# A change to a kernel

A Trainium2 kernel in raw Bass. Each change is traced through the code before it is run; then its result is given, and at the end why.

## The inputs

From the reference program:

~~~python
D_MODEL = 1024
BATCH = 1
SEQ = 512
DEPTH = 2
PLE_DIM = 256
RET_HEADS = 4
RET_DK = 128
RET_DV = 128
RET_CHUNK = 128
POOL_WINDOWS = (2, 4, 8, 16)
POOL_GROUP = 128
POOL_WIDTH = len(POOL_WINDOWS) * POOL_GROUP
AB_IN = RET_HEADS * (2 * RET_DK + 2 * RET_DV) + POOL_WIDTH
AB_MIX = RET_HEADS * RET_DV + POOL_WIDTH
C_HEADS = 16
C_HEAD_DIM = 64
C_Q_RANK = 256
C_KV_RANK = 256
IDX_HEADS = 8
IDX_DIM = 64
IDX_TOPK_MAX = 256
Q_BLOCK = 128
C_IN = C_Q_RANK + C_KV_RANK + IDX_HEADS * IDX_DIM + IDX_DIM + IDX_HEADS
N_GROUPS = 4
EXPERTS_PER_GROUP = 8
N_EXPERTS = N_GROUPS * EXPERTS_PER_GROUP
TOPK_IN_GROUP = 2
EXPERT_FF = 512
MOE_BLOCK = 128
ALPHA = (2.0 * DEPTH) ** 0.25
BETA = (8.0 * DEPTH) ** -0.25
LN_EPS = 1e-5
N_EVEN = (DEPTH + 1) // 2
N_ODD = DEPTH // 2
kernel_name = "hybrid_retention_pool_dsa_hmoe"
~~~

The reference program's inputs, by name, type and shape:

~~~text
x: float32 [1, 512, 1024]
p: float32 [2, 1, 512, 256]
ab_w_in: float32 [1, 1024, 2560]
ret_gn_g: float32 [1, 512]
pool_w: float32 [1, 4, 128, 128]
pool_scale: float32 [1, 512]
ab_w_out: float32 [1, 1024, 1024]
c_w_in: float32 [1, 1024, 1096]
c_q_norm: float32 [1, 256]
c_kv_norm: float32 [1, 256]
c_w_uq: float32 [1, 256, 1024]
c_w_uk: float32 [1, 256, 16, 64]
c_w_uv: float32 [1, 256, 16, 64]
c_w_out: float32 [1, 1024, 1024]
ln1_g: float32 [2, 1024]
ln1_b: float32 [2, 1024]
ln2_g: float32 [2, 1024]
ln2_b: float32 [2, 1024]
moe_w_group: float32 [2, 1024, 4]
moe_b_group: float32 [2, 4]
moe_w_expert: float32 [2, 1024, 32]
moe_b_expert: float32 [2, 32]
moe_w_gu: float32 [2, 32, 1024, 1024]
moe_w_down: float32 [2, 32, 512, 1024]
ple_w_gate: float32 [2, 1024, 1024]
ple_w_proj: float32 [2, 256, 1024]
~~~

## The kernel

This version passes the check below. Parts that the changes do not touch are left out, as marked.

~~~python
from contextlib import ExitStack
import concourse.bass as bass
from concourse import mybir
F32 = mybir.dt.float32
BF16 = mybir.dt.bfloat16
U32 = mybir.dt.uint32
I32 = mybir.dt.int32
ALU = mybir.AluOpType
ACT = mybir.ActivationFunctionType
AX = mybir.AxisListType
P = 128
SEQ = 512
D = 1024
T = SEQ // P
KD = D // P
NB = 512
# ... lines 17 to 20 left out
AH, HD = 16, 64
RANK = 256
IH = 8
# ... lines 24 to 36 left out
def build(nc, A, out):
    ctx = ExitStack()
    ctx.enter_context(nc.allow_non_contiguous_dma(reason="small vectors to one feature per partition"))
    with ctx:
# ... lines 41 to 61 left out
        def three(ap, b):
            return ap.rearrange("p (a b) -> p a b", b=b)
# ... lines 64 to 86 left out
        PS = ctx.enter_context(nc.psum_tensor("PS", [P, 8, NB], F32))
# ... lines 88 to 90 left out
        class Jobs:
# ... lines 92 to 95 left out
            def wait_full(self, eng, j):
                eng.wait_ge(self.full, j + 1)
            def wait_emptied(self, eng, j):
                o = self.owners[j]
                eng.wait_ge(self.emptied[o], self.owners[:j + 1].count(o))
            def wait_all_emptied(self, eng):
                for o, s in self.emptied.items():
                    eng.wait_ge(s, self.owners.count(o))
            def sem_of(self, j):
                return self.emptied[self.owners[j]]
        class Own:
            def __init__(self, eng, name):
                self.eng, self.sem, self.n = eng, sem(name), 0
            def done(self, ins):
                self.n += 1
                ins.then_inc(self.sem, 1)
                self.eng.wait_ge(self.sem, self.n)
# ... lines 113 to 115 left out
            def wait(self):
                self.eng.wait_ge(self.sem, self.n)
        class Turn:
# ... lines 119 to 126 left out
            def act(self, act, t):
                act.wait_ge(self.full, t + 1)
                act.activation(XT[:, 0:4, t * P:(t + 1) * P], three(PS[:, self.bank(t), :], P), ACT.Copy)\
# ... lines 130 to 134 left out
            def wait(self, eng, t):
                eng.wait_ge(self.by_act, t + 1)
                eng.wait_ge(self.by_dve, t + 1)
        class TurnByAct(Turn):
            def act(self, act, t):
                act.wait_ge(self.full, t + 1)
                for u in range(2):
                    act.activation(XT[:, 4 * u:4 * u + 4, t * P:(t + 1) * P], three(PS[:, self.bank(t) + u, :], P),
                                   ACT.Copy).then_inc(self.by_act, 1)
            def wait(self, eng, t):
                eng.wait_ge(self.by_act, 2 * (t + 1))
# ... lines 146 to 149 left out
        class Norm:
# ... lines 151 to 155 left out
            def dve_tile(self, dve, own, t):
# ... lines 157 to 159 left out
                own.mark(dve.scalar_tensor_tensor(X[:, t, :], X[:, t, :], mv[:, t, 0:1], ln_g[:, :],
                                                  ALU.subtract, ALU.mult))
                dve.wait_ge(self.std, t + 1)
                own.done(dve.reciprocal(rstd[:, t:t + 1], rstd[:, 8 + t:9 + t]))
                dve.scalar_tensor_tensor(X[:, t, :], X[:, t, :], rstd[:, t:t + 1], ln_b[:, :],
                                         ALU.mult, ALU.add).then_inc(self.done, 1)
# ... lines 166 to 169 left out
        def load_ln(eng, g, b, s):
            eng.dma_start(ln_g[:, :], g.partition_broadcast(P)).then_inc(s, 16)
            eng.dma_start(ln_b[:, :], b.partition_broadcast(P)).then_inc(s, 16)
# ... lines 173 to 178 left out
        def load_gu(eng, l, q, e, halves=(0, 1)):
            for u in halves:
# ... lines 181 to 183 left out
                eng.dma_start(dst, src).then_inc(gu_in[l][q][u], 16)
        def load_dn(eng, l, q, e):
            src = A["moe_w_down"][l][bass.ds(e, 1)]
            eng.dma_start(pair[q][1][:, :].rearrange("p (e k n) -> p e k n", e=1, k=FF // P),
                          src.rearrange("e (k p) n -> p e k n", p=P)).then_inc(dn_in[l][q], 16)
        def load_last_gu(eng, l):
            for u, w in enumerate((w3, w4)):
                eng.dma_start(three(w[:, :], D), rows(A["moe_w_gu"][l, NE - 1, u * NB:(u + 1) * NB, :], D))\
                   .then_inc(last_in[0][l], 16)
        def load_last_dn(eng, l):
            eng.dma_start(three(XT[:, :, :].rearrange("p k s -> p (k s)"), D), rows(A["moe_w_down"][l, NE - 1], D))\
# ... lines 195 to 221 left out
        with nc.Block() as block:
# ... lines 223 to 244 left out
            def _(act):
# ... lines 246 to 256 left out
                for j in range(PROJ):
# ... lines 258 to 262 left out
                    act.activation(dst, PS[:, j % 8, :], ACT.Silu if c == 3 else ACT.Copy)\
                       .then_inc(pj.sem_of(j), 1)
            @block.vector
            def _(dve):
# ... lines 267 to 269 left out
                def pool_group(g):
# ... lines 271 to 276 left out
                    own.done(dve.tensor_tensor(src[:, 0:WMAX], src[:, 0:WMAX], EDGE[:, g, :], ALU.mult))
                    own.done(dve.scalar_tensor_tensor(UT[:, g, :], src, 1.0 / WINDOWS[g], UT[:, g, :],
                                                      ALU.mult, ALU.subtract))
# ... lines 280 to 322 left out
        s_o = sem("s_o")
# ... lines 324 to 328 left out
        with nc.Block() as block:
# ... lines 330 to 336 left out
            def _(pe):
# ... lines 338 to 348 left out
                for h in range(RH + 2):
# ... lines 350 to 355 left out
                    if 1 <= h <= RH:
# ... lines 357 to 363 left out
                        m.then_inc(s_o, 1)
# ... lines 365 to 370 left out
            def _(dve):
                own = Own(dve, "own_ret")
                dve.wait_ge(s_dec, 16)
                for h in range(RH + 1):
                    if h < RH:
                        for kb in range(T):
                            dve.wait_ge(s_score, 4 * h + (kb + 1 if kb < 2 else 4))
                            if h >= 2 and kb == 0:
                                dve.wait_ge(s_o, h - 1)
                            dve.tensor_tensor(ST[h % 2][kb], SB[kb], DEC[:, h, 0:SEQ - kb * P], ALU.mult)\
                               .then_inc(s_st, 1)
                    if h >= 1:
                        g = h - 1
                        hs = slice(g * P, (g + 1) * P)
                        dve.wait_ge(s_o, g + 1)
# ... lines 386 to 392 left out
                        own.done(dve.reciprocal(rstd[:, g * T:(g + 1) * T], rstd[:, g * T:(g + 1) * T]))
                        for t in range(T):
                            i = g * T + t
                            own.mark(dve.tensor_scalar(RN[:, t, hs], PS[:, g, t * P:(t + 1) * P], mv[:, i, 0:1],
                                                       rstd[:, i:i + 1], ALU.subtract, ALU.mult))
                        own.wait()
                        dve.tensor_tensor(RN[:, :, hs], RN[:, :, hs], SG[:, :, hs], ALU.mult).then_inc(s_rn, 1)
            @block.scalar
            def _(act):
                act.wait_ge(s_const, 80)
                act.wait_ge(s_gain, 32)
                for j, (kind, i) in enumerate(LAST):
                    mt.wait_full(act, j)
                    k = i if kind == "turn" else 4 + i
                    act.activation(MT[:, k, :], PS[:, 7, :], ACT.Copy, scale=gains[:, k:k + 1])\
# ... lines 408 to 463 left out
        def out_projection(l, mixed, w_halves, w_sems, load_first, then_load):
# ... lines 465 to 470 left out
            with nc.Block() as block:
# ... lines 472 to 498 left out
                def _(dve):
                    own = Own(dve, f"{n}_own")
                    dve.wait_ge(s_ln, 64 * l + 32)
                    for t in range(T):
                        for c in range(2):
                            sums.wait_full(dve, 2 * t + c)
                            xs = X[:, t, c * NB:(c + 1) * NB]
                            dve.scalar_tensor_tensor(xs, xs, ALPHA, PS[:, 2 * t + c, :], ALU.mult, ALU.add)\
# ... lines 507 to 551 left out
        def route(l):
# ... lines 553 to 556 left out
            with nc.Block() as block:
# ... lines 558 to 586 left out
                def _(dve):
# ... lines 588 to 601 left out
                    dve.tensor_scalar(R["ngmax"], R["gtop"][:, :, 0], -1.0, None, ALU.mult).then_inc(s_gmax, 1)
# ... lines 603 to 608 left out
                    own.done(dve.tensor_tensor(R["chosen"], R["EL"],
                                               over_columns(R["ohg"].rearrange("p t g -> p (t g)"), EPG), ALU.mult))
# ... lines 611 to 622 left out
                    for j in range(2):
                        own.mark(dve.scalar_tensor_tensor(ef[:, j, :], gf, float(EPG), ef[:, j, :],
                                                          ALU.mult, ALU.add))
# ... lines 626 to 634 left out
                    for k in range(2):
                        own.mark(dve.scalar_tensor_tensor(VALUES[:, :, k * NE:(k + 1) * NE],
                                                          over_columns(entry[:, :, k], NE), float(NOWHERE), OH,
                                                          ALU.subtract, ALU.mult))
                    dve.wait_ge(s_rank, 1)
                    for j in range(2):
                        own.mark(dve.tensor_tensor(R["rank"][:, j * T:(j + 1) * T, :], OH[:, j * T:(j + 1) * T, :], RK,
                                                   ALU.mult))
# ... lines 643 to 647 left out
                    own.mark(dve.reciprocal(R["gw"], R["gsum"]))
                    dve.wait_ge(s_ex, 1)
                    own.done(dve.tensor_scalar(R["ex1"], R["ex"], 1.0, None, ALU.add))
                    own.done(dve.reciprocal(R["ex1"], R["ex1"]))
                    own.done(dve.tensor_tensor(R["gate"][:, 0, :], R["ex1"], R["gw"], ALU.mult))
                    own.done(dve.tensor_tensor(R["gate"][:, 1, :], R["ex"], R["gate"][:, 0, :], ALU.mult))
                    gates = R["gate"].rearrange("p j t -> p (j t)")
                    own.done(dve.tensor_tensor(VALUES[:, :, 2 * NE:3 * NE], over_columns(gates, NE), OH, ALU.mult))
# ... lines 656 to 658 left out
                    own.mark(dve.scalar_tensor_tensor(R["rows"], MP[:, 0:2 * NE], 2.0,
                                                      half_col[:, 1:2].broadcast_to([P, 2 * NE]), ALU.mult, ALU.add))
# ... lines 661 to 672 left out
        def wait_alone(eng, semaphore, value, tick):
            eng.wait_ge(semaphore, value)
            eng.sem_inc(tick, 1)
# ... lines 676 to 692 left out
        def gate_up(pe, q, gu, half):
            for k in range(half * KD // 2, (half + 1) * KD // 2):
# ... lines 695 to 709 left out
        def copy_gathered(act, q):
            return act.activation(xeT[q].rearrange("p (u c) s -> p c u s", u=2),
                                  PS[:, q, :].rearrange("p (c u s) -> p c u s", c=4, u=2), ACT.Copy)
        def silu(act, q):
            return act.activation(sa, PS[:, 2 + q, 0:FF // 2], ACT.Silu)
        def times_up(dve, q):
            return dve.tensor_tensor(ga, sa, PS[:, 2 + q, FF // 2:FF], ALU.mult)
# ... lines 717 to 719 left out
        def list_further(dve, own, s_place):
            ef = R["ef"]
            own.done(dve.scalar_tensor_tensor(three(R["place_f"], T), ef, float(TABLE), R["pos"],
                                              ALU.mult, ALU.add))
# ... lines 724 to 730 left out
            own.done(dve.tensor_tensor(R["keys"], R["flags"], R["more_key"], ALU.mult))
# ... lines 732 to 734 left out
            own.done(dve.tensor_scalar(R["top"], R["top"], -1.0, float(NE * TABLE), ALU.mult, ALU.add))
            own.done(dve.tensor_copy(R["start_i"], R["top"]))
            own.done(dve.tensor_scalar(R["expert_i"], R["start_i"], 9, None, ALU.arith_shift_right))
        def experts(l, then_load):
# ... lines 739 to 757 left out
            with nc.Block() as block:
# ... lines 759 to 814 left out
                def _(pe):
                    def one(q, i, first=False):
# ... lines 817 to 820 left out
                        for half, done in enumerate((s_gu_half, s_gu)):
                            if a is None:
                                pe.wait_ge(last_in[0][l], 32)
                            else:
                                pe.wait_ge(gu_in[l][a][half], 16 * loads + 16)
                            gate_up(pe, q, last_gu if a is None else gu_of[a], half).then_inc(done[q], 1)
# ... lines 827 to 845 left out
                def _(act):
                    def one(q, i, first=False):
# ... lines 848 to 852 left out
                        elif not first:
# ... lines 854 to 858 left out
                        act.activation(ys[q], PS[:, 6 + q, :], ACT.Copy,
# ... lines 860 to 869 left out
                def _(dve):
                    def one(q, i, first=False):
# ... lines 872 to 876 left out
                        elif not first:
# ... lines 878 to 889 left out
        def further_passes(l):
# ... lines 891 to 895 left out
            def run(eng, body, tick):
                count = eng.value_load(R["n_more_i"], min_val=0, max_val=MORE)
                with eng.If(count > 0):
                    with eng.Fori(0, count) as i:
                        body(i)
                        wait_alone(eng, s["scat"], 16 * i + 16, tick)
            with nc.Block() as block:
# ... lines 903 to 918 left out
                def _(dve):
                    def body(i):
                        dve.wait_ge(s["meta"], 32 * i + 32)
                        dve.scalar_tensor_tensor(take1[1], meta1[:, 0:1], 2.0, half_col[:, 0:1], ALU.mult, ALU.add)\
                           .then_inc(s["idx"], 1)
                        dve.scalar_tensor_tensor(put1[1], meta1[:, 1:2], 2.0, half_col[:, 0:1], ALU.mult, ALU.add)\
# ... lines 925 to 954 left out
                def _(act):
                    def body(i):
# ... lines 957 to 962 left out
                        act.activation(ys[1], PS[:, 7, :], ACT.Copy, scale=meta1[:, 2:3]).then_inc(s["y"], 1)
# ... lines 964 to 970 left out
        def load_injection(eng, l, s_wp):
            eng.dma_start(three(pair[1][1][:, 0:2 * D], D), rows(A["ple_w_proj"][l], D)).then_inc(s_wp, 16)
            eng.dma_start(PTOK, A["p"][l, 0].rearrange("(t p) c -> p t c", p=P)).then_inc(s_wp, 16)
        def injection(l, s_wg, s_wp, loads, after_tile, turn_after):
# ... lines 975 to 986 left out
            with nc.Block() as block:
                @block.sync
                def _(sp):
                    for t in range(T):
                        for j, Y in enumerate((Y0, Y1)):
# ... lines 992 to 1054 left out
                def _(act):
                    fetch_sqrt(act)
                    def keep(units):
                        for u in units:
                            act.wait_ge(s_pw, u + 1)
                            act.activation(PWP[:, u, :], PS[:, 2 + u % 6, :], ACT.Copy).then_inc(s_pwc, 1)
                    act.wait_ge(s_pt, 1)
                    act.activation(PTR[:, 0, :], PS[:, 2, :], ACT.Copy).then_inc(s_ptc, 1)
# ... lines 1063 to 1088 left out
                def _(dve):
# ... lines 1090 to 1093 left out
                    for t in range(T + 2):
                        if t < T:
                            dve.wait_ge(s_y[t], 32)
                            own.done(dve.scalar_tensor_tensor(X[:, t, :], X[:, t, :], ALPHA, Y0[:, t, :],
                                                              ALU.mult, ALU.add))
# ... lines 1099 to 1104 left out
                        if t >= 2:
                            for c in range(2):
                                u = 2 * (t - 2) + c
                                dve.wait_ge(s_sig, u + 1)
                                own.done(dve.tensor_tensor(sig[u % 4], sig[u % 4], PWP[:, u, :], ALU.mult))
# ... lines 1110 to 1113 left out
        WKI = three(w4[:, 0:KD * (HD + IH)], HD + IH)
        WIT = w4[HD:HD + IH, 1088:1600]
# ... lines 1116 to 1128 left out
        SEL = list(range(1, T))
        width = [(t + 1) * P for t in range(T)]
        at = {1: 0, 2: 256, 3: 640}
        IS = {t: w3[:, at[t]:at[t] + width[t]] for t in SEL}
        WK = {t: slim[1][:, at[t]:at[t] + width[t]] for t in SEL}
# ... lines 1134 to 1143 left out
        def load_indexer_weights(sp):
            sp.dma_start(WKI, rows(A["c_w_in"][0, :, D:D + HD + IH], HD + IH)).then_inc(s_ki, 16)
            sp.dma_start(gains[:, 8:10], A["c_q_norm"][0].rearrange("(k p) -> p k", p=P)).then_inc(s_cgain, 16)
            sp.dma_start(gains[:, 10:12], A["c_kv_norm"][0].rearrange("(k p) -> p k", p=P)).then_inc(s_cgain, 16)
        def latents():
# ... lines 1149 to 1157 left out
            units = [(t, h) for h in range(IH) for t in SEL]
            per_chunk = 2 * len(SEL)
            with nc.Block() as block:
# ... lines 1161 to 1165 left out
                def _(pe):
# ... lines 1167 to 1171 left out
                    def scores(c):
                        pe.wait_ge(s_qic, c + 1)
                        for i in range(per_chunk * c, per_chunk * (c + 1)):
                            t, h = units[i]
                            if i >= 2:
                                pe.wait_ge(s_relu, i - 1)
                            pe.matmul(PS[:, 6 + i % 2, 0:width[t]], QI[:, h // 2, t * P:(t + 1) * P],
                                      KI[:, h % 2, 0:width[t]], start=True, stop=True).then_inc(s_is, 1)
                    pe.wait_ge(s_ki, 16)
                    for k in range(KD):
                        m = pe.matmul(PS[0:HD + IH, 4, :], WKI[:, k, :], XT[:, k, :], start=(k == 0),
# ... lines 1183 to 1187 left out
                    for t in range(T):
                        m = pe.transpose(PS[:, 5, t * IH:(t + 1) * IH], WIT[:, t * P:(t + 1) * P],
                                         ident[HD:HD + IH, HD:HD + IH])
# ... lines 1191 to 1206 left out
                    pe.wait_ge(s_relu, len(units))
# ... lines 1208 to 1216 left out
                    for j in range(24):
# ... lines 1218 to 1221 left out
                        for k in range(2):
                            if j < 8:
                                lhsT, rhs = UQ[:, k, j * P:(j + 1) * P], CT[:, k, :]
                            elif j < 16:
# ... lines 1226 to 1232 left out
                def _(act):
                    def copy_queries(c):
                        act.wait_ge(s_qi, c + 1)
                        act.activation(QI[:, c, :], PS[:, c, :], ACT.Copy).then_inc(s_qic, 1)
                    def rectify(c):
                        for i in range(per_chunk * c, per_chunk * (c + 1)):
                            t, h = units[i]
# ... lines 1240 to 1242 left out
                            act.activation(relu[i % 2][:, 0:width[t]], PS[:, 6 + i % 2, 0:width[t]], ACT.Relu)\
                               .then_inc(s_relu, 1)
                    act.wait_ge(s_key, 1)
                    for u in range(2):
                        act.activation(KI[u * HD:(u + 1) * HD, u, :], PS[0:HD, 4, :], ACT.Copy)\
                           .then_inc(s_keyc, 1)
                    act.activation(WIT, PS[HD:HD + IH, 4, :], ACT.Copy).then_inc(s_wtc, 1)
                    copy_queries(0)
                    act.wait_ge(s_wi, 1)
                    act.activation(WI, three(PS[:, 5, 0:T * IH], IH), ACT.Copy).then_inc(s_wic, 1)
# ... lines 1253 to 1259 left out
                    for t in range(T):
# ... lines 1261 to 1273 left out
                        for u in range(2):
                            act.activation(CQ[:, t, u * RANK:(u + 1) * RANK], PS[:, t, u * RANK:(u + 1) * RANK],
                                           ACT.Copy, scale=sq[:, 8 + 2 * t + u:9 + 2 * t + u]).then_inc(s_cq, 1)
                    act.wait_ge(s_cgain, 32)
                    for c in range(4):
                        act.wait_ge(s_ct, c + 1)
                        act.activation(CT[:, c, :], PS[:, 4 + c, :], ACT.Copy, scale=gains[:, 8 + c:9 + c])\
                           .then_inc(s_ctc, 1)
                    for j in range(24):
                        up.wait_full(act, j)
                        src = PS[:, j % 8, :]
                        if j < 8:
                            act.activation(QH[0:HD, 0, j, :], src[0:HD, :], ACT.Copy, scale=HD ** -0.5)
                            act.activation(QH[HD:P, 1, j, :], src[HD:P, :], ACT.Copy, scale=HD ** -0.5)\
                               .then_inc(up.sem_of(0), 1)
                        elif j < 16:
                            act.activation(KH[:, j - 8, :], src, ACT.Copy).then_inc(up.sem_of(0), 1)
                        else:
                            t, c = (j - 16) // 2, j % 2
                            act.activation(VH[:, t, c * NB:(c + 1) * NB], src, ACT.Copy).then_inc(up.sem_of(0), 1)
                @block.vector
                def _(dve):
                    own = Own(dve, f"{n}_own")
                    dve.wait_ge(s_wic, 1)
                    for i, (t, h) in enumerate(units):
                        dve.wait_ge(s_relu, i + 1)
                        r, w = relu[i % 2][:, 0:width[t]], WI[:, t, h:h + 1]
                        if h == 0:
                            dve.tensor_scalar(IS[t], r, w, None, ALU.mult).then_inc(s_acc, 1)
                        else:
                            dve.wait_ge(s_acc, i - len(SEL) + 1)
                            dve.scalar_tensor_tensor(IS[t], r, w, IS[t], ALU.mult, ALU.add).then_inc(s_acc, 1)
                    dve.wait_ge(s_dist, 16)
                    dve.wait_ge(s_mask, len(SEL))
                    inverse_after = [TOPK // 64 * (t + 1) for t in range(T)]
                    last = {}
                    def step(t, ins):
                        own.mark(ins)
                        last[t] = own.n
                    for r in range(TOPK // 8):
                        cur = IS if r == 0 else WK
                        for t in SEL:
                            if r > 0:
                                dve.wait_ge(own.sem, last[t])
                            step(t, dve.max(m8[t], cur[t]))
                        for t in SEL:
                            dve.wait_ge(own.sem, last[t])
                            step(t, dve.match_replace(WK[t], m8[t], cur[t], LOWEST))
                        if r in inverse_after:
                            t = inverse_after.index(r)
                            inv = sq[:, 8 + 2 * t:10 + 2 * t]
                            dve.wait_ge(s_rms, t + 1)
                            dve.reciprocal(inv, inv).then_inc(s_inv, 1)
                    for t in SEL:
                        dve.wait_ge(own.sem, last[t])
                        step(t, dve.tensor_tensor(IS[t], IS[t], WK[t], ALU.is_equal))
                    for t in SEL:
                        dve.wait_ge(own.sem, last[t])
                        own.mark(dve.scalar_tensor_tensor(IS[t], IS[t], BIG, DIST[:, SEQ - width[t]:SEQ],
                                                          ALU.mult, ALU.add))
                    own.wait()
                @block.gpsimd
                def _(pool):
                    pool.memset(KI[HD:P, 0, :], 0.0).then_inc(s_half, 1)
                    pool.wait_ge(s_half, 1)
                    pool.memset(KI[0:HD, 1, :], 0.0).then_inc(s_half, 1)
                    pool.wait_ge(s_half, 2)
                    for n_, t in enumerate(SEL):
                        pool.wait_ge(s_acc, len(units) - len(SEL) + n_ + 1)
                        d = IS[t][:, t * P:(t + 1) * P]
                        pool.affine_select(out=d, in_=d, compare_op=ALU.is_ge, fill=LOWEST, base=0,
                                           pattern=[[-1, P]], channel_multiplier=1).then_inc(s_mask, 1)
                        pool.wait_ge(s_mask, n_ + 1)
                    pool.wait_ge(s_full, T)
                    pool.memset(QH[HD:P, 0, :, :], 0.0).then_inc(s_half, 1)
                    pool.wait_ge(s_half, 3)
                    pool.memset(QH[0:HD, 1, :, :], 0.0).then_inc(s_half, 1)
                    pool.wait_ge(s_half, 4)
            Stages.end()
        DMASK = {t: IS[t] for t in SEL}
        DMASK[0] = DIST[:, SEQ - P:SEQ]
        LGS = 8
        LG = [w3[:, 1536 + b * NB:2048 + b * NB] for b in range(5)] + [w1[:, b * NB:(b + 1) * NB] for b in range(3)]
        PTS = [w2[:, b * NB:(b + 1) * NB] for b in range(4)]
        nmax = w2[:, 2048:2112]
        rsum = w2[:, 2112:2176]
        rden = w2[:, 2176:2240]
# ... lines 1361 to 1378 stand in the diff
                    for i in range(0, N + LAG_V, 2):
                        for j in (i, i + 1):
                            if j < N:
                                t, h = units[j]
                                if j >= 2:
                                    pe.wait_ge(s_l, j - 1)
                                pe.matmul(PS[:, j % 2, 0:width[t]], QH[:, h % 2, h // 2, t * P:(t + 1) * P],
                                          KH[:, h // 2, 0:width[t]], start=True, stop=True).then_inc(s_s, 1)
                            j -= LAG_T
                            if 0 <= j < N:
                                t, h = units[j]
                                pe.wait_ge(s_n[j % 2], j // 2 + 1)
                                if j >= 2:
                                    pe.wait_ge(s_ptc, j - 1)
                                for kb in range(t + 1):
                                    m = pe.transpose(PS[:, 2 + j % 2, kb * P:(kb + 1) * P],
                                                     LG[j % LGS][:, kb * P:(kb + 1) * P], ident[:, :])
                                m.then_inc(s_pt, 1)
                        j = i - LAG_V
# ... lines 1398 to 1409 stand in the diff
                                                  start=(kb == 0), stop=(kb == t))
                            m.then_inc(s_pv, 1)
                @block.vector
# ... lines 1413 to 1424 stand in the diff
                            dve.wait_ge(s_pt, i - LGS + 1)
                        g = LG[i % LGS][:, 0:width[t]]
                        dve.scalar_tensor_tensor(g, DMASK[t], -slope[h], PS[:, i % 2, 0:width[t]],
# ... lines 1428 to 1444 stand in the diff
                        if i < N:
                            t, h = units[i]
                            act.wait_ge(s_max, i + 1)
                            g = LG[i % LGS][:, 0:width[t]]
                            act.activation(g, g, ACT.Exp, bias=nmax[:, i:i + 1],
                                           accum_out=rsum[:, i:i + 1]).then_inc(s_p, 1)
                        j = i - LAG_T
                        if j >= 0:
                            t, h = units[j]
                            act.wait_ge(s_pt, j + 1)
                            if j >= 4:
# ... lines 1456 to 1468 stand in the diff
            Stages.end()
        s_wg = [[lasting(f"s_wg{l}{c}") for c in range(2)] for l in range(2)]
        s_wp = [lasting(f"s_wp{l}") for l in range(2)]
        s_out = lasting("s_out")
        def before_out(l):
            def load_first(sp):
                if l == 1:
                    load_gu(sp, 1, 0, 0)
                    load_dn(sp, 1, 0, 0)
                load_last_gu(sp, l)
            return load_first
        def after_out(l):
            def then_load(sp, sums):
                sums.wait_full(sp, 7)
                load_gu(sp, l, 1, 1)
                load_dn(sp, l, 1, 1)
            return then_load
        def layer_end(l, loads, after_tile, turn_after):
            route(l)
            experts(l, lambda sp: load_injection(sp, l, s_wp[l]))
            further_passes(l)
            injection(l, s_wg[l], s_wp[l], loads, after_tile, turn_after)
        def next_layer_loads(sp, norm):
            load_latent_weights(sp)
            sp.wait_ge(norm.done, T)
            load_indexer_weights(sp)
            load_ln(sp, A["ln1_g"][1], A["ln1_b"][1], s_ln)
        def store_tiles(sp, s_done):
            for t in range(T):
                sp.wait_ge(s_done, 2 * t + 2)
                sp.dma_start(out[0, t * P:(t + 1) * P, :], X[:, t, :]).then_inc(s_out, 16)
            sp.wait_ge(s_out, 16 * T)
        out_projection(0, MT, w_out0, s_wout, before_out(0), after_out(0))
        layer_end(0, next_layer_loads, lambda sp, s_done: None, True)
        latents()
        attention()
        WO = three(wide[0][:, :], D)
        out_projection(1, MC, [WO[:, :, 0:NB], WO[:, :, NB:D]], [s_cwout], before_out(1), after_out(1))
        layer_end(1, lambda sp, norm: None, store_tiles, False)
_INS = ['x', 'p', 'ab_w_in', 'ret_gn_g', 'pool_w', 'pool_scale', 'ab_w_out', 'c_w_in', 'c_q_norm', 'c_kv_norm',
        'c_w_uq', 'c_w_uk', 'c_w_uv', 'c_w_out', 'ln1_g', 'ln1_b', 'ln2_g', 'ln2_b', 'moe_w_group', 'moe_b_group',
        'moe_w_expert', 'moe_b_expert', 'moe_w_gu', 'moe_w_down', 'ple_w_gate', 'ple_w_proj']
def constants(np):
    f = np.float32
    p = np.arange(P)
    j = np.arange(SEQ)
    c = {"c_ident": np.eye(P), "c_tri": (p[:, None] < p[None, :]), "c_iota": np.tile(np.arange(NE), (P, 1)),
         "c_half": np.stack([p // SLOTS, p // SLOTS + 2 * NOWHERE], axis=1),
         "c_slot": np.tile(p % SLOTS, (P, 1)), "c_tok": np.arange(T)[None, :] * P + p[:, None],
         "c_eps": np.tile([LN_EPS, RMS_EPS], (P, 1))}
    diff = j[None, :] - p[:, None]
    gamma = 1.0 - 2.0 ** (-5.0 - np.arange(RH))
    c["c_decay"] = np.where(diff[None] >= 0, gamma[:, None, None] ** np.maximum(diff, 0)[None] * P ** -0.5, 0.0)
    c["c_edge"] = np.array([[w / min(t + 1, w) for t in range(WMAX)] for w in WINDOWS])
    c["c_empty"] = np.tile([NOWHERE, NOWHERE, 0.0, 0.0], (P, NB // 4))
    e, b = np.meshgrid(np.arange(NE), np.arange(1, 8), indexing="ij")
    c["c_more"] = np.stack([(NE * TABLE - (TABLE * e + SLOTS * b)).ravel(), (SLOTS * b).ravel()])
    dist = (SEQ - P) + p[:, None] - j[None, :]
    c["c_dist"] = np.where(dist >= 0, dist, BIG)
    return {k: np.ascontiguousarray(v.astype(f)) for k, v in c.items()}
def kernel(**inputs):
    import numpy as _np
    import concourse.bacc as _bacc
    from concourse import mybir as _mybir
    from concourse.bass_utils import run_bass_kernel_spmd as _run
    nc = _bacc.Bacc("TRN2", target_bir_lowering=False, num_devices=1)
    arrays, args = {}, {}
    given = {name: _np.ascontiguousarray(inputs[name]) for name in _INS}
    given.update(constants(_np))
    for name, a in given.items():
        arrays[f"in_{name}"] = a
        args[name] = nc.dram_tensor(f"in_{name}", a.shape, _mybir.dt.from_np(a.dtype), kind="ExternalInput").ap()
    out = nc.dram_tensor("out", (1, SEQ, D), _mybir.dt.float32, kind="ExternalOutput").ap()
    build(nc, args, out)
    r = _run(nc, [arrays], core_ids=[0])
    return r.results[0]["out"]
~~~

## The check

Each version is built for the chip and then run in the instruction-level simulator with its race detector on. The run must end, and the outputs must be finite and agree with the reference within bounds. A version can fail by a data race, a semaphore race, a deadlock, NaN or inf, wrong values, a read of memory that it has not written, or a refusal by the build. The simulator fills memory that was never written with NaN and refuses most reads of bytes that still belong to an earlier tile. The race detector takes semaphore waits and drains, with what follows from them, as order. Queue order serves between TensorE's matmuls and transposes, except in the row-tile case below; on another engine it does not order a compute instruction's write after an earlier compute instruction's read, whatever the distance. It also counts as data races, when nothing orders them, two engines on one PSUM bank and 32-partition quadrant, reads included; two matmuls from different row tiles of one tiling mode into one bank and quadrant; and two Pool instructions in which different Q7 cores both read or both write the same 16 partitions, the cores being counted from each operand's start partition. A wait on an engine's compute instruction covers its earlier compute instructions. Most reads of SBUF or PSUM bytes last written under another tensor's name are refused, padding included.

## Change 1, to the kernel above

~~~diff
--- before.py
+++ after.py
@@ -1361,18 +1361,22 @@
         MC = three(slim[1][:, :], SEQ)
         def attention():
             n = "att"
-            units = [(t, h) for t in range(T) for h in range(AH)]
+            PHASES = ((3, 0), (2, 1))
+            units = [(t, 2 * g + u) for tiles in PHASES for g in range(AH // 2) for t in tiles for u in range(2)]
             N = len(units)
-            LAG_R, LAG_T, LAG_V = 1, 4, 6
+            HALF = N // 2
+            bank_of = {t: 4 + 2 * i for tiles in PHASES for i, t in enumerate(tiles)}
+            LAG_T, LAG_V = 4, 6
             s_s, s_l, s_max, s_p = sem(f"{n}_s"), sem(f"{n}_l"), sem(f"{n}_max"), sem(f"{n}_p")
             s_r, s_n = sem(f"{n}_r"), [sem(f"{n}_n_{e}") for e in ("pool", "dve")]
             s_pt, s_ptc, s_pv = sem(f"{n}_pt"), sem(f"{n}_ptc"), sem(f"{n}_pv")
             s_o = [sem(f"{n}_o_{e}") for e in ("act", "dve")]
             slope = [2.0 ** (-8.0 * (h + 1) / AH) for h in range(AH)]
-            def finish(eng, copy, half, t):
-                eng.wait_ge(s_pv, AH // 2 * (t + 1))
-                copy(MC[:, 4 * half:4 * half + 4, t * P:(t + 1) * P], three(PS[:, 4 + 2 * (t % 2) + half, :], P))\
-                    .then_inc(s_o[half], 1)
+            def finish(eng, copy, half, phase):
+                eng.wait_ge(s_pv, HALF // 2 * (phase + 1))
+                for tile in PHASES[phase]:
+                    copy(MC[:, 4 * half:4 * half + 4, tile * P:(tile + 1) * P],
+                         three(PS[:, bank_of[tile] + half, :], P)).then_inc(s_o[half], 1)
             with nc.Block() as block:
                 @block.tensor
                 def _(pe):
@@ -1398,12 +1402,12 @@
                         if j >= 0:
                             t, h = units[j]
                             pe.wait_ge(s_ptc, j + 2)
-                            if t >= 2 and h == 0:
+                            if j == HALF:
                                 for s in s_o:
-                                    pe.wait_ge(s, t - 1)
+                                    pe.wait_ge(s, 2)
                             for kb in range(t + 1):
                                 for u in range(2):
-                                    m = pe.matmul(PS[u * HD:(u + 1) * HD, 4 + 2 * (t % 2) + h // 8,
+                                    m = pe.matmul(PS[u * HD:(u + 1) * HD, bank_of[t] + h // 8,
                                                      (h // 2 % 4) * P:(h // 2 % 4 + 1) * P],
                                                   VH[:, kb, (h + u) * HD:(h + u + 1) * HD],
                                                   PTS[(j + u) % 4][:, kb * P:(kb + 1) * P],
@@ -1413,12 +1417,11 @@
                 def _(dve):
                     def invert(i):
                         dve.wait_ge(s_p, i + 1)
-                        dve.reciprocal(rden[:, i:i + 1], rsum[:, i:i + 1]).then_inc(s_r, 1)
+                        dve.reciprocal(rden[:, i - 1:i + 1], rsum[:, i - 1:i + 1]).then_inc(s_r, 1)
                     def divide(i):
-                        if i % 2 == 1:
-                            dve.wait_ge(s_r, i + 1)
-                            g = LG[i % LGS][:, 0:width[units[i][0]]]
-                            dve.tensor_scalar(g, g, rden[:, i:i + 1], None, ALU.mult).then_inc(s_n[1], 1)
+                        dve.wait_ge(s_r, i // 2 + 1)
+                        g = LG[i % LGS][:, 0:width[units[i][0]]]
+                        dve.tensor_scalar(g, g, rden[:, i:i + 1], None, ALU.mult).then_inc(s_n[1], 1)
                     for i, (t, h) in enumerate(units):
                         dve.wait_ge(s_s, i + 1)
                         if i >= LGS:
@@ -1428,17 +1431,15 @@
                                                  ALU.mult, ALU.add).then_inc(s_l, 1)
                         dve.wait_ge(s_l, i + 1)
                         dve.tensor_reduce(nmax[:, i:i + 1], g, AX.X, ALU.max, negate=True).then_inc(s_max, 1)
-                        if i >= LAG_R:
-                            invert(i - LAG_R)
-                        if i > LAG_R:
-                            divide(i - LAG_R - 1)
-                        if h == 10 and t >= 1:
-                            finish(dve, dve.tensor_copy, 1, t - 1)
-                    for i in range(N - LAG_R, N):
-                        divide(i - 1)
-                        invert(i)
+                        if i % 2 == 0 and i >= 2:
+                            invert(i - 1)
+                        elif i >= 3:
+                            divide(i - 2)
+                        if i == HALF + 8:
+                            finish(dve, dve.tensor_copy, 1, 0)
+                    invert(N - 1)
                     divide(N - 1)
-                    finish(dve, dve.tensor_copy, 1, T - 1)
+                    finish(dve, dve.tensor_copy, 1, 1)
                 @block.scalar
                 def _(act):
                     for i in range(N + LAG_T):
@@ -1456,13 +1457,13 @@
                                 act.wait_ge(s_pv, (j - 4) // 2 + 1)
                             act.activation(PTS[j % 4][:, 0:width[t]], PS[:, 2 + j % 2, 0:width[t]],
                                            ACT.Copy).then_inc(s_ptc, 1)
-                            if h == 8 and t >= 1:
-                                finish(act, lambda o, a: act.activation(o, a, ACT.Copy), 0, t - 1)
-                    finish(act, lambda o, a: act.activation(o, a, ACT.Copy), 0, T - 1)
+                            if j == HALF + 3:
+                                finish(act, lambda o, a: act.activation(o, a, ACT.Copy), 0, 0)
+                    finish(act, lambda o, a: act.activation(o, a, ACT.Copy), 0, 1)
                 @block.gpsimd
                 def _(pool):
                     for i in range(0, N, 2):
-                        pool.wait_ge(s_r, i + 1)
+                        pool.wait_ge(s_r, i // 2 + 1)
                         g = LG[i % LGS][:, 0:width[units[i][0]]]
                         pool.tensor_scalar(g, g, rden[:, i:i + 1], None, ALU.mult).then_inc(s_n[0], 1)
                         pool.wait_ge(s_n[0], i // 2 + 1)
~~~

### Trace

**Step 1. Hunks in order.**
- Hunk 1a: `units` becomes two phases, tiles (3, 0) then (2, 1). It adds `HALF` and `bank_of`, and drops `LAG_R`.
- Hunk 1b: `finish` takes a phase, waits on `s_pv`, copies two tiles from PS banks 4..7 into MC, and adds 2 to `s_o[half]`.
- Hunk 2 (tensor): the wait on `s_o` moves to `j == HALF` with value 2; the PV bank becomes `bank_of[t] + h // 8`.
- Hunk 3 (vector): `invert` does two columns of rsum/rden with one `s_r` increment per pair; `divide` waits `i // 2 + 1`.
- Hunk 4 (vector): a new schedule of `invert`/`divide`; `finish` at `i == HALF + 8` and at the end.
- Hunk 5 (scalar): `finish` at `j == HALF + 3` and at the end.
- Hunk 6 (gpsimd): the `s_r` wait value becomes `i // 2 + 1`.

**Step 2. Units and banks.** AH = 16, so each phase has 8 * 2 * 2 = 32 units; N = 64, HALF = 32. Units 0..3 are (3,0), (3,1), (0,0), (0,1); unit 32 is (2,0). Each even j has an even h, and j+1 is the next head of the same tile, so `(h + u)` and `PTS[(j + u) % 4]` still pair. `bank_of` is {3: 4, 0: 6, 2: 4, 1: 6}, so h // 8 gives banks 4, 5 or 6, 7. Scores use banks 0, 1 and transposes 2, 3. Are tiles of one phase disjoint? Yes, 4/5 against 6/7. Phase 1 reuses phase 0's banks, so the evacuation wait is needed.

**Step 3. Accumulation.** Could a `start` in a bank spoil an earlier head's columns? The Trainium skill says on its PSUM page that the first-matmul flag clears written-bits over the bank and quadrants, not data. Each head pair's kb loop ends before the next pair starts, and the two u halves lie in different quadrants. Earlier columns keep their sums.

**Step 4. Reciprocals, first trips.** DVE i = 2 runs `invert(1)`: it waits `s_p` >= 2, writes rden columns 0:2, and makes `s_r` 1. DVE i = 3 runs `divide(1)`, which waits `s_r` >= 1. Pool i = 0 waits `s_r` >= 1. At i = 4, `invert(3)` makes `s_r` 2; at i = 5, `divide(3)` waits 2. At the end, i = 62 inverts 61, i = 63 divides 61, and the tail `invert(63)` makes `s_r` 32 before `divide(63)`, which waits 32. Every column pair has its two Exp sums behind the `s_p` wait. `s_n[1]` counts odd units in order, matching `pe.wait_ge(s_n[j % 2], j // 2 + 1)`.

**Step 5. Slot reuse.** DVE at unit i writes LG[i % 8] behind `s_pt` >= i - 7. That transpose follows `s_n`, which follows the divide, the inversion and the Exp, so a wider or narrower tile in that slot has no outstanding reader. The score bank waits `s_l` >= j - 1; the transpose bank waits `s_ptc` >= j - 1; PTS waits `s_pv` >= (j - 4) // 2 + 1. All count units, not tiles, so the new order leaves them valid.

**Step 6. Early progress.** PE i = 4 issues score 4, then transpose 0 (needs Pool unit 0, from DVE i = 2), score 5, and transpose 1 (needs `divide(1)`, DVE i = 3). PE i = 6 needs `s_r` 2 from DVE i = 4, whose score 4 is already issued, and `divide(3)` at DVE i = 5, whose score 5 is issued too. PV 0 then needs `s_ptc` 2, from ACT iteration 5, which needs `s_max` 6. All are reachable, so the new schedule does not stall the start.

**Step 7. The phase change on PE.** The loop is `for i in range(0, N + LAG_V, 2)` with `j = i - LAG_V`. At i = 36, PV j = 30 runs; it is the sixteenth pair, so `s_pv` reaches 16, which is `HALF // 2 * 1` as `finish` requires. At i = 38 the order is score 38, transpose 34, score 39, transpose 35, then j = 32. There PE meets `pe.wait_ge(s_ptc, 34)` and then `if j == HALF: for s in s_o: pe.wait_ge(s, 2)`. By then `s_s` can have reached 40 (scores 0..39). Score 40 belongs to PE i = 40, behind this wait on the same instruction stream.

**Step 8. Who raises `s_o[0]`?** ACT does, at its `j == 35`, which is iteration 39. Beforehand it needs `s_max` >= 40 (DVE unit 39, whose score 39 is issued) and `s_pt` >= 36 (transpose 35). Transpose 35 needs `s_n[1]` >= 18, from `divide(35)` at DVE i = 37, which is reachable. ACT then finds `s_pv` 16 and copies banks 4 and 6, so `s_o[0]` becomes 2. This half is met in time.

**Step 9. Who raises `s_o[1]`?** DVE's `finish(dve, dve.tensor_copy, 1, 0)` is the only source for phase 0, and stands under `if i == HALF + 8`, i = 40. That iteration begins with `dve.wait_ge(s_s, i + 1)`, so `s_s` >= 41. Does anything raise `s_s` to 41 earlier? Only `pe.matmul(PS[:, j % 2, ...])...then_inc(s_s, 1)` for j = 40, at PE i = 40, behind the i = 38 wait. So PE waits for `s_o[1]` >= 2, and DVE waits for `s_s` >= 41 before it can reach the copy. Neither can advance. DVE finishes i = 39 and stops at the top of i = 40; ACT passes its own finish and stops at iteration 40, on `s_max` >= 41; Pool stops at unit 40, for `s_r` 21. The cycle depends on no timing.

**Step 10. Could the counts be off by one?** LAG_V = 6 and HALF = 32 give i = 38; scores issued up to and including that trip are 0..39. A DVE finish at i = 39 would need `s_s` 40 and could run; i = 40 is one trip too late. The lines between `j = i - LAG_V` and the wait appear in the diff (`if j >= 0:` onward), so no unseen PE score lies there.

**Step 11. Remaining places.** `finish` copies PSUM to SBUF on ACT (banks 4, 6) and DVE (banks 5, 7), legal for both engines, with PE held off by the `s_o` waits. The final `finish(..., 1)` waits `s_pv` 32, the count of all 64 units. The two-column reciprocal is an ordinary SBUF operand. No space grows.

**Step 12. Weighing.** No race, unwritten read or illegal operand was found ahead of PV 32. The circular wait between PE at i = 38 (`s_o[1]` >= 2) and DVE at i = 40 (`s_s` >= 41) is certain on every schedule. The forecast is that the run stops in the attention block, as a deadlock.

Verdict before the run: it deadlocks (chance of passing: 2 in 100).

### Result

The version deadlocked.

~~~text
DeadlockException: Deadlock detected!
simulate(): machine quiescent with 36 timeline(s) still parked — deadlock:
  core 0 I-3771: parked on SemWait { wait: SyncWait { sync_type: semaphore, id: 194, ant_name: Some("att_o_dve"), wait_mode: sem_ge_imm, wait_value: Some(2), wait_reg: None }, receive_overhead_ns: 29 }
  core 0 I-4311: parked on SemWait { wait: SyncWait { sync_type: semaphore, id: 181, ant_name: Some("att_s"), wait_mode: sem_ge_imm, wait_value: Some(41), wait_reg: None }, receive_overhead_ns: 11 }
  core 0 I-4678: parked on SemWait { wait: SyncWait { sync_type: semaphore, id: 183, ant_name: Some("att_max"), wait_mode: sem_ge_imm, wait_value: Some(41), wait_reg: None }, receive_overhead_ns: 8 }
[cut]
~~~

## Trying a fix

Step 9 found this fault: I-3771 is PE waiting for att_o_dve at 2, I-4311 is DVE waiting for att_s at 41, ahead of the copy under `if i == HALF + 8:`; I-4678, att_max at 41, is ACT behind them. The message is cut. The DVE copy must come by unit 39.

~~~diff
--- before.py
+++ after.py
@@ -1436,5 +1436,5 @@
                         elif i >= 3:
                             divide(i - 2)
-                        if i == HALF + 8:
+                        if i == HALF + 6:
                             finish(dve, dve.tensor_copy, 1, 0)
                     invert(N - 1)
~~~

At unit 38 DVE needs att_s 39, which PE raises before its evacuation wait. The copy's att_pv 16 comes from PE trip 36, whose scores and transposes need DVE work only through unit 35, and ACT copies through 31. Hence no new cycle appears. The copy still follows all of phase 0, and PE still waits for both engines. Bank ownership and counts stay unchanged; a hidden fault in later stages or left-out lines is the remaining risk. Chance of passing: 93 in 100.

The patched version passed the check.

The run confirms that moving DVE's copy to unit 38 ends the circular wait and that the change as patched passes; it was not run on a chip. The patch cures the fault and gives up little: the copy comes two units earlier, so DVE may wait there for `s_pv` 16 before taking up unit 39. The literal 6 equals `LAG_V`, and would have to be checked again if that lag changed.

## Why change 1 failed

The rule comes from the code: an engine must not wait for something that another engine can do only after an instruction queued behind that wait.

Before the change, DVE copied a tile at `h == 10` of the next one: tile 0 on its trip 26, twelve trips before PE's wait. A chip would hang too, since the waits can never be met, which the Trainium skill's hang page lists as a usual cause.

The trace in hindsight. The forecast was right. Steps 7 and 9 decided it, and what they say of the cycle between PE and DVE holds.

Step 9 is false in one place: "Pool stops at unit 40, for `s_r` 21". DVE's last inversion is `invert(37)` on trip 38, which leaves `s_r` at 19. Pool unit 38 waits for 38 // 2 + 1 = 20, so Pool stops at unit 38. The cycle does not depend on this.

The patched version passed with the banks, slot reuse and reciprocal pairing of the change as they were, so the simulator found no fault in them.

To carry over. In a software pipeline, compare the trip on which a buffer is evacuated with the trip on which the engine that reuses it waits for the copy: of the waiting engine's work, the copy may depend, directly or through other engines, only on what stands before that wait.
